# Slot accounting for the shared ring of weight loads and the split tiles that `turn` places in it

A Trainium2 kernel in Tile, reviewed for correctness before it was run.

## The reference

~~~python
import jax
import jax.numpy as jnp
from jax import lax
import numpy as np
D_MODEL = 2048
BATCH = 1
SEQ = 256
DEPTH = 2
MLSTM_HEADS = 4
MLSTM_V_DIM = D_MODEL // (2 * MLSTM_HEADS)
MLSTM_QK_DIM = MLSTM_V_DIM // 2
MLSTM_CHUNK = 64
CONV_WIDTH = 4
HEAD_DIM = 64
ATTN_HEADS = D_MODEL // (2 * HEAD_DIM)
KV_HEADS = 4
WINDOW = 128
ATTN_BLOCK = WINDOW
D_FF = 4 * D_MODEL
NORM_EPS = 1e-6
N_MOD = 6
MLSTM_QK_W = MLSTM_HEADS * MLSTM_QK_DIM
MLSTM_V_W = MLSTM_HEADS * MLSTM_V_DIM
ATTN_Q_W = ATTN_HEADS * HEAD_DIM
ATTN_KV_W = KV_HEADS * HEAD_DIM
D_MIX = MLSTM_V_W + ATTN_Q_W
IN_SIZES = (MLSTM_QK_W, MLSTM_QK_W, MLSTM_V_W, MLSTM_V_W, MLSTM_HEADS, MLSTM_HEADS, ATTN_Q_W, ATTN_KV_W, ATTN_KV_W)
D_IN = sum(IN_SIZES)
kernel_name = 'hymba_mlstm_swa_sink_alibi_sandwich_adaln'
def rms_norm(x, g):
    xf = x.astype(jnp.float32)
    y = xf * lax.rsqrt(jnp.mean(xf * xf, axis=-1, keepdims=True) + NORM_EPS)
    return (y * g.astype(jnp.float32)).astype(x.dtype)
def causal_depthwise_conv(x, w, b):
    y = lax.conv_general_dilated(
        x, w[:, None, :].astype(x.dtype), window_strides=(1,),
        padding=((CONV_WIDTH - 1, 0),), dimension_numbers=('NWC', 'WIO', 'NWC'),
        feature_group_count=x.shape[-1])
    return y + b.astype(x.dtype)
def mlstm_chunkwise(q, k, v, i_pre, f_pre):
    B, S, H, Dk = q.shape
    Dv = v.shape[-1]
    L = MLSTM_CHUNK
    NC = S // L
    q = q.reshape(B, NC, L, H, Dk) * (Dk ** -0.5)
    k = k.reshape(B, NC, L, H, Dk)
    v = v.reshape(B, NC, L, H, Dv)
    ig = i_pre.reshape(B, NC, L, H)
    b = jnp.cumsum(jax.nn.log_sigmoid(f_pre).reshape(B, NC, L, H), axis=2)
    b_end = b[:, :, -1]
    a = b_end[:, :, None] - b + ig
    m_loc = jnp.max(a, axis=2)
    kw = k * jnp.exp(a - m_loc[:, :, None])[..., None]
    C_loc = jnp.einsum('bclhk,bclhv->bchkv', kw, v)
    n_loc = jnp.sum(kw, axis=2)
    def step(carry, inp):
        C, n, m = carry
        be, ml, Cl, nl = inp
        m_new = jnp.maximum(be + m, ml)
        s_prev = jnp.exp(be + m - m_new)
        s_loc = jnp.exp(ml - m_new)
        C_new = s_prev[..., None, None] * C + s_loc[..., None, None] * Cl
        n_new = s_prev[..., None] * n + s_loc[..., None] * nl
        return (C_new, n_new, m_new), (C, n, m)
    init = (jnp.zeros((B, H, Dk, Dv), q.dtype), jnp.zeros((B, H, Dk), q.dtype), jnp.zeros((B, H), q.dtype))
    xs = tuple(jnp.moveaxis(t, 1, 0) for t in (b_end, m_loc, C_loc, n_loc))
    _, (C_prev, n_prev, m_prev) = lax.scan(step, init, xs)
    C_prev = jnp.moveaxis(C_prev, 0, 1)
    n_prev = jnp.moveaxis(n_prev, 0, 1)
    m_prev = jnp.moveaxis(m_prev, 0, 1)
    causal = jnp.tril(jnp.ones((L, L), dtype=bool))
    Dlog = b[:, :, :, None, :] - b[:, :, None, :, :] + ig[:, :, None, :, :]
    Dlog = jnp.where(causal[None, None, :, :, None], Dlog, -jnp.inf)
    inter = b + m_prev[:, :, None, :]
    m_t = jnp.maximum(inter, jnp.max(Dlog, axis=3))
    Pqk = jnp.exp(Dlog - m_t[:, :, :, None, :]) * jnp.einsum('bcthd,bcshd->bctsh', q, k)
    s_inter = jnp.exp(inter - m_t)
    num = (jnp.einsum('bctsh,bcshv->bcthv', Pqk, v)
           + s_inter[..., None] * jnp.einsum('bcthd,bchdv->bcthv', q, C_prev))
    den = jnp.sum(Pqk, axis=3) + s_inter * jnp.einsum('bcthd,bchd->bcth', q, n_prev)
    h = num / jnp.maximum(jnp.abs(den), jnp.exp(-m_t))[..., None]
    return h.reshape(B, S, H, Dv)
def sliding_window_sink_attention(q, k, v, sinks):
    B, S, Hq, Dh = q.shape
    Hkv = k.shape[2]
    G = Hq // Hkv
    T = ATTN_BLOCK
    NB = S // T
    f32 = jnp.float32
    qb = q.astype(f32).reshape(B, NB, T, Hkv, G, Dh) * (Dh ** -0.5)
    def banded(t):
        tb = t.astype(f32).reshape(B, NB, T, Hkv, Dh)
        prev = jnp.pad(tb, ((0, 0), (1, 0), (0, 0), (0, 0), (0, 0)))[:, :-1]
        return jnp.concatenate([prev, tb], axis=2)
    kb, vb = banded(k), banded(v)
    scores = jnp.einsum('bnqhgd,bnkhd->bnhgqk', qb, kb)
    r = jnp.arange(T)[:, None]
    u = jnp.arange(2 * T)[None, :]
    dist = r + T - u
    key_pos = jnp.arange(NB)[:, None] * T + jnp.arange(2 * T)[None, :] - T
    valid = ((dist >= 0) & (dist < WINDOW))[None] & (key_pos >= 0)[:, None, :]
    slopes = jnp.exp2(-8.0 * (jnp.arange(Hq, dtype=f32) + 1.0) / Hq).reshape(Hkv, G)
    alibi = -slopes[:, :, None, None] * dist.astype(f32)
    scores = jnp.where(valid[None, :, None, None], scores + alibi[None, None], -jnp.inf)
    sink = sinks.astype(f32).reshape(Hkv, G)[None, None, :, :, None, None]
    m = jnp.maximum(jnp.max(scores, axis=-1, keepdims=True), sink)
    p = jnp.exp(scores - m)
    probs = p / (jnp.sum(p, axis=-1, keepdims=True) + jnp.exp(sink - m))
    out = jnp.einsum('bnhgqk,bnkhd->bnqhgd', probs, vb)
    return out.reshape(B, S, Hq, Dh)
def token_mixer(h, w_in, conv_w, conv_b, b_i, b_f, g_mlstm_head, g_attn_out, attn_sinks, w_out):
    B, S, _ = h.shape
    f32 = jnp.float32
    proj = h @ w_in
    offs = [int(o) for o in np.cumsum(IN_SIZES)[:-1]]
    q_m, k_m, v_m, o_m, i_pre, f_pre, q_a, k_a, v_a = jnp.split(proj, offs, axis=-1)
    qk = jax.nn.silu(causal_depthwise_conv(jnp.concatenate([q_m, k_m], axis=-1), conv_w, conv_b))
    q_m, k_m = jnp.split(qk, 2, axis=-1)
    hm = mlstm_chunkwise(
        q_m.reshape(B, S, MLSTM_HEADS, MLSTM_QK_DIM).astype(f32),
        k_m.reshape(B, S, MLSTM_HEADS, MLSTM_QK_DIM).astype(f32),
        v_m.reshape(B, S, MLSTM_HEADS, MLSTM_V_DIM).astype(f32),
        (i_pre + b_i).astype(f32), (f_pre + b_f).astype(f32))
    hm = rms_norm(hm, g_mlstm_head) * jax.nn.sigmoid(o_m.reshape(B, S, MLSTM_HEADS, MLSTM_V_DIM).astype(f32))
    hm = hm.reshape(B, S, MLSTM_V_W).astype(h.dtype)
    ha = sliding_window_sink_attention(
        q_a.reshape(B, S, ATTN_HEADS, HEAD_DIM),
        k_a.reshape(B, S, KV_HEADS, HEAD_DIM),
        v_a.reshape(B, S, KV_HEADS, HEAD_DIM), attn_sinks)
    ha = rms_norm(ha.reshape(B, S, ATTN_Q_W), g_attn_out).astype(h.dtype)
    return jnp.concatenate([hm, ha], axis=-1) @ w_out
def squared_relu_mlp(h, w_up, w_down):
    return jnp.square(jax.nn.relu(h @ w_up)) @ w_down
def setup_inputs(seed: int = 0) -> dict:
    key = jax.random.key(seed)
    ks = jax.random.split(key, 24)
    nrm = jax.random.normal
    L = DEPTH
    def gain(k, shape):
        return 1.0 + 0.05 * nrm(k, shape, jnp.float32)
    return {
        'x': nrm(ks[0], (BATCH, SEQ, D_MODEL), jnp.float32),
        'c': nrm(ks[1], (BATCH, D_MODEL), jnp.float32),
        'w_ada': 0.5 * D_MODEL ** -0.5 * nrm(ks[2], (L, D_MODEL, N_MOD * D_MODEL), jnp.float32),
        'b_ada': 0.02 * nrm(ks[3], (L, N_MOD * D_MODEL), jnp.float32),
        'g_pre_mix': gain(ks[4], (L, D_MODEL)),
        'g_post_mix': gain(ks[5], (L, D_MODEL)),
        'g_pre_mlp': gain(ks[6], (L, D_MODEL)),
        'g_post_mlp': gain(ks[7], (L, D_MODEL)),
        'w_in': D_MODEL ** -0.5 * nrm(ks[8], (L, D_MODEL, D_IN), jnp.float32),
        'conv_w': CONV_WIDTH ** -0.5 * nrm(ks[9], (L, CONV_WIDTH, 2 * MLSTM_QK_W), jnp.float32),
        'conv_b': 0.02 * nrm(ks[10], (L, 2 * MLSTM_QK_W), jnp.float32),
        'b_i': 0.1 * nrm(ks[11], (L, MLSTM_HEADS), jnp.float32),
        'b_f': jnp.linspace(3.0, 6.0, MLSTM_HEADS, dtype=jnp.float32)[None, :] + 0.1 * nrm(ks[12], (L, MLSTM_HEADS), jnp.float32),
        'g_mlstm_head': gain(ks[13], (L, MLSTM_HEADS, MLSTM_V_DIM)),
        'g_attn_out': gain(ks[14], (L, ATTN_Q_W)),
        'attn_sinks': 0.5 * nrm(ks[15], (L, ATTN_HEADS), jnp.float32),
        'w_out': D_MIX ** -0.5 * nrm(ks[16], (L, D_MIX, D_MODEL), jnp.float32),
        'w_up': D_MODEL ** -0.5 * nrm(ks[17], (L, D_MODEL, D_FF), jnp.float32),
        'w_down': D_FF ** -0.5 * nrm(ks[18], (L, D_FF, D_MODEL), jnp.float32),
    }
def reference(x, c, w_ada, b_ada, g_pre_mix, g_post_mix, g_pre_mlp, g_post_mlp, w_in, conv_w, conv_b,
              b_i, b_f, g_mlstm_head, g_attn_out, attn_sinks, w_out, w_up, w_down):
    c_act = jax.nn.silu(c)
    for l in range(DEPTH):
        mod = c_act @ w_ada[l] + b_ada[l]
        shift_a, scale_a, gate_a, shift_m, scale_m, gate_m = [m[:, None, :] for m in jnp.split(mod, N_MOD, axis=-1)]
        h = rms_norm(x, g_pre_mix[l]) * (1.0 + scale_a) + shift_a
        y = token_mixer(h, w_in[l], conv_w[l], conv_b[l], b_i[l], b_f[l], g_mlstm_head[l],
                        g_attn_out[l], attn_sinks[l], w_out[l])
        x = x + gate_a * rms_norm(y, g_post_mix[l])
        h = rms_norm(x, g_pre_mlp[l]) * (1.0 + scale_m) + shift_m
        y = squared_relu_mlp(h, w_up[l], w_down[l])
        x = x + gate_m * rms_norm(y, g_post_mlp[l])
    return x
_drawn_inputs = setup_inputs
def setup_inputs(seed=0):
    import zlib
    import numpy as np
    out = dict(_drawn_inputs(seed))
    spreads = {}
    factors = {'g_post_mlp': 2.854,
     'conv_b': 8.0,
     'b_i': 64.0,
     'g_mlstm_head': 21.615,
     'g_attn_out': 11.638,
     'g_post_mix': 2.751,
     'attn_sinks': 3.57}
    for name, (base, spread) in spreads.items():
        noise = np.random.default_rng([zlib.crc32(name.encode()), seed]).standard_normal(out[name].shape)
        drawn = base * np.exp(spread * noise) if base else spread * noise
        out[name] = jnp.asarray(drawn.astype(out[name].dtype))
    for name, factor in factors.items():
        out[name] = (out[name] * factor).astype(out[name].dtype)
    return out
~~~

## The kernel before

This version deadlocked:

~~~text
DeadlockException: Deadlock detected!
Tile hi96_0_3637 (needed by I-3673, InstActivation from kernel.py::225) is waiting for a slot of tag 'raw' of pool 'raw' (bufs=6); all of that tag's slots are held by raw120_3557, raw121_3559, raw122_3582, raw123_3600, raw124_3655, raw125_3671.
If the tiles on a line above must be live at the same time, raise bufs= for their tag or give some of them another tag.
  line 1282, in kernel: with _tile.TileContext(nc) as tc:
~~~

Parts that the change does not touch are left out, as marked.

~~~python
from contextlib import ExitStack, nullcontext
import concourse.bass as bass
import concourse.tile as tile
from concourse import mybir
from concourse._compat import with_exitstack
F32 = mybir.dt.float32
F32R = mybir.dt.float32r
BF16 = mybir.dt.bfloat16
I32 = mybir.dt.int32
AF = mybir.ActivationFunctionType
ALU = mybir.AluOpType
AX = mybir.AxisListType
PSUM = bass.MemoryType.PSUM
P = 128
D = 2048
KT = D // P
S = 256
DEPTH = 2
EPS = 1e-6
NH = 4
DK = 128
DV = 256
BIG = 1e30
NL = 234
O_GPM, O_GPL, O_CW, O_CB, O_GM, O_GA, O_SK, O_BI = 0, 16, 32, 64, 72, 80, 88, 104
O_BA, O_GQM, O_GQL = 106, 202, 218
NCOL = DEPTH * NL
K_ID, K_DIST, K_CAUS = 0, 128, 512
NCONST = 640
@with_exitstack
def hymba_kernel(ctx: ExitStack, tc: tile.TileContext, x_d, c_d, cols_d, cons_d, wada_d,
                 wst_d, wsu_d, win_d, wg_d, wout_d, wup_d, wdn_d, out_d):
    nc = tc.nc
    G = nc.gpsimd
    strict = {"on": False, "last": {}}
    class Engine:
        def __init__(self, engine):
            self.engine = engine
        def __getattr__(self, name):
            make = getattr(self.engine, name)
            last = strict["last"].get(self)
            if not strict["on"] and last is None:
                return make
            def pinned(*args, **kw):
                if not strict["on"]:
                    with tc.issue_after(last):
                        return make(*args, **kw)
# ... lines 48 to 51 left out
    V, A, T = Engine(nc.vector), Engine(nc.scalar), Engine(nc.tensor)
    def pool(name, bufs=1, **kw):
        return ctx.enter_context(tc.tile_pool(name=name, bufs=bufs, **kw))
    cp = pool("const")
    xp = pool("xres")
    rawp = pool("raw", bufs=6)
    hip = pool("whi", bufs=4)
    lop = pool("wlo", bufs=4)
# ... lines 60 to 68 left out
    x = xp.tile([P, 2, D], F32, name="x")
    cols = cp.tile([P, NCOL], F32, name="cols")
    cons = cp.tile([P, NCONST], F32, name="cons")
    cact = cp.tile([P, D], F32, name="cact")
    zrow = cp.tile([4, P], F32, name="zrow")
    orow = cp.tile([4, P], F32, name="orow")
# ... lines 75 to 77 left out
    eps = cp.tile([P, 1], F32, name="eps")
# ... lines 79 to 81 left out
    YW = 2 * (DV + 1)
    CH = [slice(c * 512, (c + 1) * 512) for c in range(4)]
    TK = [slice(0, P), slice(P, S)]
    def ytile(name):
        return yp.tile([P, YW], F32, tag="y", name=name)[:, 0:512]
    def both_parts(name):
        return htp.tile([P, 4, 2, S], F32R, tag="ht", name=name)
    def square_sum(src, acc, name, **kw):
        jk = jkp.tile([P, 512], BF16, tag="jk", name=name)
        return A.activation(jk[:, :src.shape[-1]], src, AF.Square, accum_out=acc, **kw).ins
    def lcol(l, off, n):
        base = l * NL + off
        return cols[:, base:base + n]
    hold = {"hi": None, "lo": None, "ada": None}
    def rsqrt(ssq, n_over, n, name):
        v, y, t = [smp.tile([P, n], F32, tag=f"rs_{a}", name=f"{name}_{a}") for a in "vyt"]
# ... lines 98 to 106 left out
    def rsqrt_one(ssq, n_over, name, between=None):
        h, y, t = [smp.tile([P, 1], F32, tag=f"rs_{a}", name=f"{name}_{a}") for a in "vyt"]
        A.activation(y, ssq, AF.Sqrt, bias=eps, scale=1.0 / n_over)
        V.tensor_scalar(h, ssq, -0.5 / n_over, -0.5 * EPS, ALU.mult, ALU.add)
        if between is not None:
            between()
        V.reciprocal(y, y)
# ... lines 114 to 116 left out
    SHA, SCA, GTA, SHM, SCM, GTM = range(6)
# ... lines 118 to 122 left out
    def weave(ws, *segments):
        at = {}
        for ads, start, upto in segments:
            for k, a in enumerate(ads):
                at.setdefault(start + int(k * (upto - start) / len(ads)), []).append(a)
        for n, w in enumerate(ws):
            plan.append(w)
            plan.extend(at.pop(n, []))
        assert not at
    UV0, UKV, UQ0, UQ1, UQM, UKM, UV1, UO0, UO1 = range(9)
    FIRST = (UV0, UKV, UQ0, UQ1)
    NUP = (4, 2)
    LAST = (0, 1, 2, 3)
    for l in range(DEPTH):
# ... lines 137 to 139 left out
        else:
            mix_w = sum((ins[u] for u in range(9) if u not in FIRST), [])
        mix_w += [h for c in range(4) for h in halves("out", l, c, wout_d[l, c])]
        ups = [halves("up", l, u, wup_d[l, u]) for u in range(16)]
        dns = [[("w", [(("dn", l, (e, c)), 0)], wdn_d[l, e, c]) for c in range(4)] for e in range(8)]
        mlp_w = []
        for e in range(8):
            mlp_w += sum(ups[max(2 * e + 2, NUP[l]):2 * e + 3], []) + dns[e] + sum(ups[max(2 * e + 3, NUP[l]):2 * e + 4], [])
        n0 = len(mix_w)
        if l == 0:
            for e in range(8):
                plan += ada_items(l, (SCA, SHA), e, e + 1)
                plan.append(("w", [(("in", l, u), 2 * e) for u in FIRST], wst_d[e]))
            ada = ada_items(0, (SCM, SHM))
            weave(mix_w, (ada_items(0, (GTA,)), 0, 8), (ada[:10], 8, n0 - 2))
            plan += [ups[u][0] for u in range(4)]
            for e, (a0, a1) in zip(range(4, 8), ((10, 11), (11, 12), (12, 14), (14, 16))):
                plan += ada[a0:a1]
                plan.append(("w", [(("up", l, u), 2 * e) for u in LAST], wsu_d[e - 4]))
            weave(mlp_w, (ada_items(0, (GTM,)) + ada_items(1, (SCA, SHA)) + ada_items(1, (SCM,)), 2, 50))
        else:
            weave(mix_w, (ada_items(1, (GTA,)), 3, 12), (ada_items(1, (SHM,)), 12, n0 - 3))
            weave([ups[u][h] for h in range(2) for u in range(2)] + mlp_w, (ada_items(1, (GTM,)), 4, 40))
    loads, subs, ada_fifo = [], [], []
    for it in plan:
        for h in range(2):
            if it[0] == "a":
                _, l, v, jp = it
                ada_fifo.append((len(loads), l, v, 2 * jp + h))
                loads.append(wada_d[l, v, 2 * jp + h])
            else:
                nb = len(it[1])
                blocks = [(it[1][0][0], it[1][0][1] + 4 * h)] if nb == 1 else it[1][nb // 2 * h:nb // 2 * (h + 1)]
                w = 4 // len(blocks)
                for i, (unit, kt) in enumerate(blocks):
                    subs += [(len(loads), unit, kt + k, w * i + k) for k in range(0, w, 2)]
                loads.append(it[2][h])
    LA, RING, AHEAD = 2, 4, 5
    raws, splits, elsewhere = {}, {}, {}
    st = {"load": 0, "split": 0, "mm": 0, "ahead": LA + 1}
    modc = [colp.tile([P, 6, KT], F32, name=f"modc{l}") for l in range(DEPTH)]
    modn = {}
    def load_to(n):
        while st["load"] <= min(n, len(loads) - 1):
            k = st["load"]
            raw = rawp.tile([P, 2048], F32, tag="raw", name=f"raw{k}")
            nc.sync.dma_start(raw, loads[k])
            raws[k] = raw
            st["load"] += 1
    def behind(what):
        return tc.issue_after(hold[what]) if hold[what] is not None else nullcontext()
    def ada_op():
        k, l, v, j = ada_fifo.pop(0)
        load_to(k + AHEAD)
        w = raws[k]
        with behind("ada"):
            V.scalar_tensor_tensor(w, w, 1.0, cact, ALU.mult, ALU.mult, accum_out=modc[l][:, v, j:j + 1])
        n = modn[l, v] = modn.get((l, v), 0) + 1
        gate = v in (GTA, GTM)
        if n % (KT if gate else 2):
            return
        j0 = 0 if gate else n - 2
        m = modc[l][:, v, j0:n]
        V.tensor_tensor(m, m, lcol(l, O_BA + 16 * v + j0, n - j0), ALU.add)
        if v in (SCA, SCM):
            g = lcol(l, (O_GPM if v == SCA else O_GPL) + j0, n - j0)
            V.scalar_tensor_tensor(m, m, 1.0, g, ALU.add, ALU.mult)
        if gate:
            V.tensor_tensor(m, m, lcol(l, O_GQM if v == GTA else O_GQL, KT), ALU.mult)
    def ada_until(l, *vs, n=KT):
        while any(modn.get((l, v), 0) < n for v in vs):
            ada_op()
    def split_hi():
        s = st["split"]
        n, unit, kt, k0 = subs[s]
        while ada_fifo and ada_fifo[0][0] < n - 3:
            ada_op()
        load_to(n + AHEAD)
        raw = raws[n][:, k0 * 512:(k0 + 2) * 512].rearrange("p (a b) -> p a b", a=2)
        if s in elsewhere:
            hi, lo = elsewhere.pop(s)()
        else:
            hi = hip.tile([P, 2, 512], F32R, tag="whi", name=f"whi{s}")
            lo = lop.tile([P, 2, 512], F32R, tag="wlo", name=f"wlo{s}")
        with behind("hi"):
            A.activation(hi, raw, AF.Copy)
        splits[s] = (unit, kt, hi, lo, raw)
    def split_lo():
        s = st["split"]
        n = subs[s][0]
        unit, kt, hi, lo, raw = splits[s]
        if ada_fifo and ada_fifo[0][0] < n:
            ada_op()
        with behind("lo"):
            V.tensor_tensor(lo, raw, hi.bitcast(F32), ALU.subtract)
        splits[s] = (unit, kt, hi, lo)
        st["split"] += 1
    def split():
        split_hi()
        split_lo()
    def split_to(n):
        while st["split"] < min(n, len(subs)):
            split()
    def prefill(n=LA):
        split_to(st["mm"] + n)
    def take():
        s = st["mm"]
        st["mm"] += 1
        return splits.pop(s)
    class Task:
        def __init__(self, gen):
            self.gen, self.done = gen, False
            tasks.append(self)
        def advance(self):
            try:
# ... lines 255 to 258 left out
        def finish(self):
            n = 0
            while not self.done:
                n += 1
                assert n < 500
                self.advance()
                if n > 3:
# ... lines 266 to 268 left out
    def side():
        for t in list(tasks):
            if not t.done:
                t.advance()
    def xalloc(name):
        live["x"] += 1
        assert live["x"] <= 4, name
        return ps_x.tile([P, 512], F32, tag="x", name=name)
    def xdone(n=1):
        live["x"] -= n
    class Unit:
        def __init__(self, name, unit, nk, act, body, spare=False, banks=2):
# ... lines 281 to 284 left out
            else:
                self.ps = [ps_mm.tile([P, 512], F32, tag="mm", name=f"{name}_{b}") for b in range(banks)]
        def mm(self, slab, **kw):
            unit, kt0, hi, lo = slab
            assert unit == self.unit, (unit, self.unit)
            for k in range(2):
                xh, xl = self.act(kt0 + k)
                self.body(self, xh, xl, hi[:, k, :], lo[:, k, :], kt0 + k, **kw)
        def slabs(self, n):
            for _ in range(n):
                prefill(st["ahead"])
                side()
                self.mm(take())
# ... lines 298 to 305 left out
        def two_slabs(self, slabs, tok, parts=(0, 1)):
            for late in parts:
                for unit, kt0, hi, lo in slabs:
                    assert unit == self.unit
                    for k in range(2):
                        h, l_ = [a[:, TK[tok]] for a in self.act(kt0 + k)]
                        wh, wl = hi[:, k, :], lo[:, k, :]
                        self.products(self.ps[tok], tok, ((l_, wh),) if late else ((h, wh), (h, wl)), kt0 + k)
        def run(self, deep=0):
            self.slabs(self.nk // 2 - deep)
            for _ in range(deep):
                st["ahead"] += 1
                self.slabs(1)
            st["ahead"] = LA + 1
            return self.ps
        def products(self, o, b, pairs, kt):
            last = kt == self.nk - 1
            for i, (a, w) in enumerate(pairs):
                T.matmul(o, a, w, start=not self.started[b], stop=last and i == 2, skip_group_check=True)
                self.started[b] = True
    def body_xs(u, xh, xl, wh, wl, kt, toks=(0, 1)):
        for tok in toks:
            h, l_ = xh[:, TK[tok]], xl[:, TK[tok]]
            pairs = ((h, wh), (l_, wh), (h, wl)) if len(toks) > 1 else ((h, wh), (h, wl), (l_, wh))
            u.products(u.ps[tok], tok, pairs, kt)
    def body_ws(u, xh, xl, wh, wl, kt):
# ... lines 332 to 335 left out
    ONES = [(j, w) for j in range(4) for w in (1, 0)]
    TWOS = [(j + k, w) for j in (0, 2) for w in (1, 0) for k in range(2)]
# ... lines 338 to 355 left out
    def gate_rows(l, v):
        while modn.get((l, v), 0) < KT or live["x"] > 3:
            yield
        ps = xalloc(f"psg{l}_{v}")
        T.transpose(ps[0:KT, 0:P], modc[l][:, v, :], ident)
        row = smp.tile([P, 4, P], F32, tag="hf", bufs=2, name=f"grow{l}_{v}")[0:KT, 0, :]
        V.tensor_copy(row, ps[0:KT, 0:P])
        xdone()
        dr = drp.tile([KT, P], F32, tag="gdr", name=f"gdr{l}_{v}")
        nc.sync.dma_start(dr, row)
        gp = gpp.tile([P, D], F32, tag="gp", name=f"gp{l}_{v}")
        nc.sync.dma_start(gp, dr.rearrange("a b -> (a b)").partition_broadcast(P))
        gps[l, v] = gp
    class PreNorm:
# ... lines 370 to 372 left out
        def gain(self, tok, between=None):
            tot = smp.tile([P, 1], F32, tag="ssq1", name=f"sst{self.tag}_{tok}")
            V.tensor_reduce(tot, self.ssy[:, tok, :], AX.X, ALU.add)
            return rsqrt_one(tot, D, f"rp{self.tag}_{tok}", between)
        def sums_of(self, tok):
            if tok not in self.sums:
                self.sums[tok] = smp.tile([P, 3, 4], F32, tag="sums", name=f"sums{self.tag}_{tok}")
# ... lines 380 to 391 left out
        def squares(self, tok):
            return smp.tile([P, 4], F32, tag="ssq4", name=f"sq{self.tag}_{tok}")
        def root(self, tok, sq):
            ssq = smp.tile([P, 1], F32, tag="ssq1", name=f"ssq{self.tag}_{tok}")
            V.tensor_reduce(ssq, sq, AX.X, ALU.add)
            self.r[tok] = rsqrt_one(ssq, D, f"rn{self.tag}_{tok}")
        def root_after(self, tok, r):
            q = smp.tile([P, 3], F32, tag="sums3", name=f"sum3{self.tag}_{tok}")
            v = smp.tile([P, 1], F32, tag="ssq1", name=f"ssq{self.tag}_{tok}")
            V.tensor_reduce(q, self.sums[tok], AX.X, ALU.add)
            V.tensor_scalar(v, q[:, 2:3], r, q[:, 1:2], ALU.mult, ALU.add)
            V.scalar_tensor_tensor(v, v, r, q[:, 0:1], ALU.mult, ALU.add)
            V.tensor_scalar(v, v, 0.0, 1.0 / D, ALU.max, ALU.mult)
            self.r[tok] = rsqrt_one(v, 1, f"rn{self.tag}_{tok}")
        def scale(self, tok, chunks, by=(1, 3)):
# ... lines 407 to 418 left out
        def group(self, g, tok):
# ... lines 420 to 423 left out
            def scaled(ks):
                for k in ks:
                    A.activation(hf[:, k, :], ps[:, k * P:(k + 1) * P], AF.Identity, bias=mods[k][1], scale=mods[k][0])
                if 3 in ks:
                    xdone()
            return (lambda: scaled((0, 1)), lambda: scaled((2, 3)), lambda: A.activation(hh, hf, AF.Copy),
                    lambda: V.tensor_tensor(hl, hf, hh.bitcast(F32), ALU.subtract))
        def whole_group(self, g, tok):
            for f in self.group(g, tok):
                f()
        def begin(self, g, tok):
            tag, l = self.tag, self.l
            ada_until(l, self.vsc, self.vsh, n=4 * g + 4)
            if g not in self.groups:
                self.groups[g] = both_parts(f"ht{tag}_{g}")
            hh, hl = [self.groups[g][:, :, a, TK[tok]] for a in range(2)]
            mods = [[modc[l][:, v, kt:kt + 1] for v in (self.vsc, self.vsh)] for kt in range(4 * g, 4 * g + 4)]
            return hh, hl, mods, smp.tile([P, 4, P], F32, tag="hf", bufs=2, name=f"hf{tag}_{g}_{tok}")
# ... lines 442 to 453 left out
        def modulate(self, e, xnT, hfp):
            tag, l, g = self.tag, self.l, e // 2
            ada_until(l, self.vsc, self.vsh, n=2 * e + 2)
            if g not in self.groups:
                self.groups[g] = both_parts(f"ht{tag}_{g}")
            hh, hl = [self.groups[g][:, 2 * (e % 2):2 * (e % 2) + 2, a, :] for a in range(2)]
            hf = hfp.tile([P, 2, S], F32, tag="r", name=f"hfs{tag}_{e}")
# ... lines 461 to 465 left out
                    A.activation(hf[:, k, :], src, AF.Identity, bias=sc, scale=gc)
                else:
                    V.tensor_scalar(hf[:, k, :], src, gc, sc, ALU.mult, ALU.add)
            A.activation(hh, hf, AF.Copy)
            V.tensor_tensor(hl, hf, hh.bitcast(F32), ALU.subtract)
        def __call__(self, kt):
            t = self.groups[kt // 4][:, kt % 4]
            return t[:, 0, :], t[:, 1, :]
        def both(self, kt):
            return self.groups[kt // 4][:, kt % 4].rearrange("p a t -> p (a t)")
    def in_ht(t):
        v = t.rearrange("p (a k) b s -> p a k (b s)", a=2)
        return v[:, 0], v[:, 1]
    def in_s(tiles):
        return [t.rearrange("p (k b) s -> p k (b s)", k=2) for t in tiles]
    def spread(s0, places, later, at):
        for i, t in enumerate(places):
            elsewhere[s0 + 1 + i] = lambda t=t: t
        for i, f in enumerate(later):
            elsewhere[s0 + 8 + at + i] = f
    def idle_products(w, n):
        ps = xalloc(f"idle{st['mm']}")
        for _ in range(n):
            T.matmul(ps, w[:, 0, 0:P], w[:, 1, :], start=True, stop=True)
        xdone()
    def turn(units, evac, early, waste, nrm, make, fixed, pauses, staged=None):
        s0 = st["mm"]
        for i in fixed:
            t = rawp.tile([P, 4, 2, S], F32R, tag="raw", name=f"hi{s0}_{i}")
            elsewhere[s0 + 8 + i] = lambda t=t: in_ht(t)
        units[0].slabs(1)
        split_to(s0 + 7)
        ready = max(fixed) + 1
        rest = []
        for i, u in enumerate(units[1:]):
            if early is not None and i == 3:
                early(0)
            side()
            rest.append((u, take()))
            u.mm(rest[-1][1], toks=(0,))
            split_to(s0 + 8 + min(ready, i + 1))
        strict["on"] = True
        for u, slab in rest[:5]:
            u.mm(slab, toks=(1,))
        evac(0)
        r0 = nrm.gain(0, lambda: nrm.branch(0, 3, waste(0)))
        if ready < 4:
            split_hi()
        nrm.root_after(0, r0)
        nrm.step(0, 0, r0)
        nrm.scale(0, (0,), ())
        if early is not None:
            early(1, 1)
        nrm.step(1, 0, r0)
        nrm.scale(0, (1,), ())
        if ready < 4:
            split_lo()
            split_hi()
            split_lo()
        steps = nrm.group(0, 0)
        for u, slab in rest[5:6]:
            u.mm(slab, toks=(1,))
        for f in steps[:3]:
            f()
        if early is not None:
            early(1, 2)
        steps[3]()
        steps = nrm.group(1, 0)
        for u, slab in rest[6:]:
            u.mm(slab, toks=(1,))
        evac(1)
# ... lines 537 to 541 left out
        steps[0]()
        r1 = nrm.gain(1, lambda: nrm.branch(1, 3, waste(1)))
        steps[1]()
        steps[2]()
        nrm.root_after(1, r1)
        split_hi()
        nrm.step(0, 1, r1)
        nrm.scale(1, (0,), ())
        steps[3]()
        split_lo()
        steps = nrm.group(0, 1)
        unit.two_slabs(four[2:], 0, (1,))
        idle_products(four[0][2], pauses[1])
        for f in steps[:3]:
            f()
        nrm.step(1, 1, r1)
        nrm.scale(1, (1,), ())
        steps[3]()
        steps = nrm.group(1, 1)
        unit.two_slabs(four[:2], 1)
        split_hi()
        split_lo()
        for f in steps:
            f()
        for tok, r in ((0, r0), (1, r1)):
            for c in (2, 3):
                nrm.step(c, tok, r)
        unit.two_slabs(four[2:], 1)
        units = [unit]
        strict["on"] = False
        hold["hi"], hold["lo"], hold["ada"] = [strict["last"][e] for e in (A, V, V)]
        for tok in range(2):
            nrm.scale(tok, range(2, 4))
        if staged:
            order, wide, small, done = staged
            xnT = {g: wide.tile([P, 4, S], F32, tag="sl", name=f"xnT{nrm.tag}_{g}") for g in (2, 3)}
            for tok in range(2):
                nrm.turn_in(xnT, tok, 2)
            strict["last"].clear()
            for m in make[1:]:
                units.append(m())
                units[-1].slabs(4)
            for e in range(4, 8):
                nrm.modulate(e, xnT, small)
                for u in order:
                    units[u].slabs(1)
                    if e == 7 and u < 3:
                        done(u, units[u])
            return units
        for g in (2, 3):
            for tok in range(2):
                nrm.whole_group(g, tok)
        strict["last"].clear()
        for m in make[1:]:
            units.append(m())
            units[-1].slabs(4)
        return units
    crow = gpp.tile([P, D], F32, tag="gp", name="crow")[0:1, :]
# ... lines 600 to 613 left out
    for l in range(DEPTH):
        L = str(l)
        def unit(u, body, nm, spare=False):
            return Unit(f"{nm}{L}", ("in", l, u), KT, hT, body, spare)
        if l == 0:
            with tc.tile_pool(name="start", bufs=1) as stp, tc.tile_pool(name="start2", bufs=2) as stp2:
                xnT = [stp.tile([P, 4, S], F32, name=f"xnT{g}") for g in range(4)]
# ... lines 621 to 631 left out
        qkp = mix.enter_context(tc.tile_pool(name="qk" + L, bufs=3))
        vp = mix.enter_context(tc.tile_pool(name="v" + L, bufs=1))
        tp = mix.enter_context(tc.tile_pool(name="tmp" + L, bufs=2))
        fl = {}
        def walloc(name, count=1):
            live["w"] += count
            assert live["w"] <= 7, name
            return tp.tile([P, 384], F32, tag="w", bufs=7, name=name)
        def talloc(name):
            live["t"] += 1
            assert live["t"] <= 3, name
            return tp.tile([P, 2, S], F32, tag="t2k", bufs=3, name=name)
        ha = {}
        kaT = vp.tile([P, 2, S], F32, name=f"kaT{L}")
        vat = vp.tile([P, 2, S], F32, name=f"vat{L}")
        ssa = smp.tile([P, 2, 4], F32, tag="ssa", name=f"ssa{L}")
        mx, nm, sm, es = [vp.tile([P, 16, 2], F32, name=f"{n}{L}") for n in ("mx", "nm", "sm", "es")]
# ... lines 649 to 654 left out
        def evac_qa(un, u):
            live["q"] += 1
            qa = qkp.tile([P, 4, S], F32, tag="qk", name=f"qa{L}_{u}")
# ... lines 658 to 665 left out
        def swa_pair(h, po):
# ... lines 667 to 676 left out
            for a, g in enumerate(heads):
                V.scalar_tensor_tensor(s[a], dist, -(2.0 ** (-8.0 * (g + 1) / 16.0)), pss[a][:, 0:384],
                                       ALU.mult, ALU.add)
                xdone()
                V.tensor_reduce(mx[:, g, 0:1], s[a][:, 0:P], AX.X, ALU.max)
                V.tensor_reduce(mx[:, g, 1:2], s[a][:, P:384], AX.X, ALU.max)
                V.tensor_scalar(nm[:, g, :], mx[:, g, :], sk[:, g:g + 1], -1.0, ALU.max, ALU.mult)
            yield
            for a, g in enumerate(heads):
# ... lines 686 to 689 left out
            for a, g in enumerate(heads):
                while live["x"] > 3:
                    yield
                pt = xalloc(f"pt{L}_{g}")
# ... lines 694 to 707 left out
        def swa_out(g, po):
# ... lines 709 to 718 left out
            for b in range(2):
                if i == 0:
                    ha[u, b] = ytile(f"ha{L}_{u}_{b}")
                o = ha[u, b].rearrange("p (a i d) -> p i a d", a=2, i=2)[:, i]
                out.append(o)
                V.tensor_tensor(o.rearrange("p a (h d) -> p a h d", h=2),
                                po[:, b * 256:b * 256 + 256].rearrange("p (a h d) -> p a h d", a=2, h=2),
# ... lines 726 to 728 left out
            for b in range(2):
                jk = jkp.tile([P, 512], BF16, tag="jk", name=f"jka{L}_{g}_{b}")
# ... lines 731 to 733 left out
        def swa():
            while ("qa", 0) not in fl or "kv" not in fl:
                yield
            pairs = [8 * u + 2 * i + b for u in range(2) for i in range(2) for b in range(2)]
            fly, nxt, outs, po = [], 0, [], None
            while nxt < 8 or fly or outs:
                for f in list(fly):
                    try:
                        next(f[0])
                    except StopIteration:
                        fly.remove(f)
                        live["q"] -= f[1] % 4 == 3
                        if f[1] % 2:
                            outs.append(swa_out(f[1] // 2, f[2]))
                            po = None
                for o in list(outs):
                    try:
                        next(o)
                    except StopIteration:
                        outs.remove(o)
                ok = nxt < 8 and len(fly) < 3 and ("qa", nxt // 4) in fl
                if ok and nxt % 2 == 0:
                    ok = po is None and live["x"] <= 1
                    if ok:
                        po = xalloc(f"po{L}_{nxt // 2}")
                if ok and live["x"] <= 2 and live["w"] <= 5 and po is not None:
                    f = (swa_pair(pairs[nxt], po), nxt, po)
                    next(f[0])
                    fly.append(f)
                    nxt += 1
                yield
            sst = smp.tile([P, 2], F32, tag="ssq2", name=f"ssat{L}")
# ... lines 766 to 773 left out
        def conv_silu(ps, u, out_scale):
            while live["q"] > 2:
                yield
            live["q"] += 1
            z = qkp.tile([P, 4, S], F32, tag="qk", name=f"z{L}_{u}")
            for j in range(4):
# ... lines 780 to 786 left out
                yield
            while live["t"] > 1:
                yield
            sg = [talloc(f"e{L}_{u}_{hlf}") for hlf in range(2)]
# ... lines 791 to 798 left out
        wg = tp.tile([P, KT, 8], F32, tag="wg", bufs=1, name=f"wg{L}")
        wgh = tp.tile([P, KT, 8], F32R, tag="wgh", bufs=1, name=f"wgh{L}")
        wgl = tp.tile([P, KT, 8], F32R, tag="wgl", bufs=1, name=f"wgl{L}")
        gc = vp.tile([P, 20], F32, name=f"gc{L}")
        mp = vp.tile([4, 1], F32, name=f"mp{L}")
        def gates():
            nc.sync.dma_start(wg, wg_d[l])
            A.activation(wgh, wg, AF.Copy)
            V.tensor_tensor(wgl, wg, wgh.bitcast(F32), ALU.subtract)
            while "gates" not in fl or live["x"] > 3:
                yield
            psg = xalloc(f"psgate{L}")
            for kt in range(KT):
                xh, xl = hT(kt)
                for i, (w, a) in enumerate(((wgh, xh), (wgh, xl), (wgl, xh))):
                    T.matmul(psg[0:8, 0:S], w[:, kt, :], a, start=kt == 0 and i == 0,
                             stop=kt == KT - 1 and i == 2)
            yield
            while live["t"] > 2:
                yield
            r1 = smp.tile([P, 2, S], F32, tag="hf", bufs=2, name=f"rows1{L}")
            r2 = smp.tile([P, 2, S], F32, tag="hf", bufs=2, name=f"rows2{L}")
# ... lines 821 to 826 left out
            yield
            while live["x"] > 3:
                yield
            psf = xalloc(f"psf{L}")
            T.matmul(psf[0:4, 0:S], ident[0:8, 4:8], both, start=True, stop=True)
            V.tensor_copy(fg, psf[0:4, 0:S])
            xdone()
            V.scalar_tensor_tensor(t1, fg, -1.0, fg, ALU.mult, ALU.min)
            yield
            A.activation(t1, t1, AF.Exp)
# ... lines 837 to 844 left out
            V.tensor_tensor(lf, lf, t1, ALU.subtract)
            V.scalar_tensor_tensor(lf, fg, 0.0, lf, ALU.min, ALU.subtract)
            for c in range(2):
                V.tensor_tensor_scan(bc[:, TK[c]], orow, lf[:, TK[c]], 0.0, ALU.mult, ALU.add)
# ... lines 849 to 851 left out
            V.tensor_scalar(ub[:, TK[0]], u_[:, TK[0]], bc[:, P - 1:P], None, ALU.add)
            V.tensor_tensor_scan(g_[:, TK[0]], zrow, u_[:, TK[0]], 0.0, ALU.add, ALU.max)
            V.tensor_tensor(mp, bc[:, P - 1:P], g_[:, P - 1:P], ALU.add)
            V.tensor_tensor_scan(g_[:, TK[1]], zrow, u_[:, TK[1]], mp, ALU.add, ALU.max)
            V.tensor_tensor(m_, bc, g_, ALU.add)
            yield
            A.activation(emm, m_, AF.Exp, scale=-1.0)
            yield
            while live["x"] > 3:
                yield
            psc = xalloc(f"pscol{L}")
# ... lines 863 to 869 left out
        frs = vp.tile([P, NH, 2], F32, name=f"frs{L}")
        def head(tok, h):
            return va[tok, h // 2][:, h % 2, 0:DV]
        def evac_v(ps, u):
            for tok in range(2):
                v_ = yp.tile([P, YW], F32, tag="y", name=f"va{L}_{tok}_{u}").rearrange("p (h d) -> p h d", h=2)
# ... lines 876 to 879 left out
        def mlstm_weights(h):
# ... lines 881 to 894 left out
            yield
            while live["x"] > 3:
                yield
            pq = xalloc(f"pq{L}_{h}")
# ... lines 899 to 905 left out
        def mlstm_w():
            while "g" not in fl or ("z", 1) not in fl:
                yield
            for h in range(NH):
                while live["x"] > 3 or live["w"] > 5:
                    yield
                yield from mlstm_weights(h)
            live["q"] -= 2
        def mlstm_out():
            while ("E", NH - 1) not in fl or (1, 1) not in va or "swa" not in fl:
                yield
            for h in range(NH):
                while live["x"] > 2:
                    yield
                ssm = smp.tile([P, 2], F32, tag="ssm", name=f"ssm{L}_{h}")
                rd = smp.tile([P, 2], F32, tag="rd", name=f"rd{L}_{h}")
# ... lines 922 to 928 left out
                dn = smp.tile([P, 2], F32, tag="dn", name=f"dn{L}_{h}")
                for c in range(2):
                    V.tensor_copy(dn[:, c:c + 1], pn[c][:, DV:DV + 1])
                V.scalar_tensor_tensor(dn, dn, -1.0, dn, ALU.mult, ALU.max)
                for c in range(2):
                    V.tensor_tensor(dn[:, c:c + 1], dn[:, c:c + 1], gc[:, 12 + 4 * c + h:13 + 4 * c + h], ALU.max)
                V.reciprocal(rd, dn)
                yield
# ... lines 937 to 944 left out
        def ogate(ps, u):
            while live["t"] > 1:
                yield
            sg = [talloc(f"og{L}_{u}_{tok}") for tok in range(2)]
            for tok in range(2):
                A.activation(sg[tok], pair(ps[tok]), AF.Sigmoid)
            yield
            while ("hm", 2 * u + 1) not in fl:
                yield
            for tok in range(2):
# ... lines 955 to 960 left out
        def concat(i):
            while ("swa" if i < 2 else ("og", i - 2)) not in fl:
                yield
            gains = lcol(l, O_GA + 4 * i, 4) if i < 2 else lcol(l, O_GM + 4 * (i - 2), 4)
# ... lines 965 to 970 left out
            for q in range(2):
                while live["x"] > 3:
                    yield
                ps = xalloc(f"psct{L}_{i}_{q}")
# ... lines 975 to 1014 left out
        uo1.slabs(2)
        tcs.append(Task(concat(1)))
        uo1.slabs(3)
        tcs.append(Task(concat(2)))
        Task(ogate(uo1.ps, 1))
        tcs.append(Task(concat(3)))
        cT = lambda kt: (cg[kt // 4][0][:, kt % 4, :], cg[kt // 4][1][:, kt % 4, :])
        yg = [[None, None] for _ in range(4)]
        ssy = smp.tile([P, 2, 4], F32, tag="ssy", name=f"ssy{L}")
# ... lines 1024 to 1037 left out
        for c in range(4):
            un = Unit(f"op{L}_{c}", ("out", l, c), KT, cT, body_xs)
            if c == 2:
                mlp = ExitStack()
                mlp.enter_context(tc.tile_pool(name="page" + L, bufs=1)).tile([P, 64], F32, name=f"page{L}")
                sp = mlp.enter_context(tc.tile_pool(name="s" + L, bufs=3))
                rp = mlp.enter_context(tc.tile_pool(name="r" + L, bufs=2))
                def s_place(i):
                    return in_s([sp.tile([P, 4, S], F32R, tag=f"s{a}", name=f"hi{L}_{i}{a}") for a in "hl"])
                spread(st["mm"] + 8, [s_place(i) for i in range(3)], [lambda i=i: s_place(3 + i) for i in range(3)], 2)
            if c == 0:
                tcs[0].finish()
# ... lines 1050 to 1060 left out
            if c < 3:
                tes.append(Task(evac_out_task(un.ps, c)))
        for t in tes:
            t.finish()
# ... lines 1065 to 1067 left out
        ssm_ = smp.tile([P, 2, 4], F32, tag="ssy", name=f"ssm_{L}")
        nxt = PreNorm(f"a{l + 1}", l + 1, SCA, SHA, ysum, ssm_) if l + 1 < DEPTH else PreNorm("f", l, 0, 0, ysum, ssm_)
        def s_tiles(u):
            sT_[u] = [sp.tile([P, 4, S], F32R, tag=f"s{a}", name=f"s{a}{L}_{u}") for a in "hl"]
            return sT_[u]
        def evac_up(un, u):
            ps = un.ps
            sh, sl = s_tiles(u)
            for b in range(2):
                r = rp.tile([P, 2, S], F32, tag="r", name=f"r{L}_{u}_{b}")
# ... lines 1078 to 1085 left out
        def evac_up_wide(un, u):
            ps = un.ps
            sh, sl = s_tiles(u)
            for b in range(2):
                r = rp.tile([P, 2, S], F32, tag="r", name=f"r{L}_{u}_{b}")
# ... lines 1091 to 1095 left out
                if un.spare:
                    xdone(2)
                V.scalar_tensor_tensor(r, r, 0.0, r, ALU.max, ALU.mult)
                A.activation(shb, r, AF.Copy)
                V.tensor_tensor(sl[:, 2 * b:2 * b + 2, :], r, shb.bitcast(F32), ALU.subtract)
                yield
        def evac_up_tokens(un, u):
            ps = un.ps
            sh, sl = s_tiles(u)
            for tok in range(2):
                r = rp.tile([P, 2, S], F32, tag="r", name=f"r{L}_{u}_{tok}")
# ... lines 1107 to 1119 left out
        tc.keep_in_program_order(A.activation(smp.tile([P, 1], F32, tag="ssq1", name=f"table{L}"), eps, AF.Sqrt))
        ups = turn([un] * 8, lambda tok: evac_out(un.ps, 3, tok), None, lambda tok: un.ps[tok], hT2,
                   [lambda u=u: Unit(f"up{L}_{u}", ("up", l, u), KT, hT2, body_ws if u else body_xs, u > 1)
                    for u in range(NUP[l])], (0, 1), (5, 5), None if l else (LAST, sp, rp, up_done))
        if l:
# ... lines 1125 to 1132 left out
        def evac_down(ps, e, c, tok, part=0):
# ... lines 1134 to 1138 left out
            if part != 2:
                V.tensor_tensor(yt, yt, ps[tok], ALU.add)
                if e == 7:
                    square_sum(yt, ssm_[:, tok, c:c + 1], f"jkd{L}_{c}_{tok}")
            if e == 7 and part != 1:
                o = yt
                if c == 3:
# ... lines 1146 to 1159 left out
        def down(e, c):
# ... lines 1161 to 1163 left out
            if c == 0:
                tups[2 * e].finish()
                tups[2 * e + 1].finish()
            return Unit(f"dn{L}_{e}_{c}", ("dn", l, (e, c)), 8, hs, body_xs, e > 0 and c < 2)
        for e in range(8):
            if e < 7:
# ... lines 1170 to 1173 left out
            for c in range(4):
                previous, un = un, down(e, c)
                if (e, c) == (7, 3):
                    break
                if l == 0 and (e, c) == (7, 2):
                    continue
                deep = l == 0 and (e, c) == (7, 1)
                if deep:
                    later = [lambda: in_s([sp.tile([P, 4, S], F32R, tag=f"s{a}", name=f"hi0_{a}") for a in "hl"])]
# ... lines 1183 to 1210 left out
def kernel(**inputs):
# ... lines 1212 to 1276 left out
    for name, v in feeds.items():
        v = _np.ascontiguousarray(v)
        arrays[f"in_{name}_dram"] = v
        args.append(nc.dram_tensor(f"in_{name}_dram", v.shape, _mybir.dt.from_np(v.dtype), kind="ExternalInput").ap())
    args.append(nc.dram_tensor("out_0_dram", (2, P, D), _mybir.dt.float32, kind="ExternalOutput").ap())
# ... lines 1282 to 1286 left out
~~~

## The change

The six-slot `raw` pool holds streamed weight loads and also a few hi/lo split tiles that must live through a phase change in `turn`. The code keeps its own list (`ring`) of tiles in slot order and a count (`left`) of uses still to be traced for each. `load_to` stops prefetching while the tile six places back still has uses, and `place` enters a split tile in that order. `turn` then interleaves placing and splitting, so each placed tile is first written before later loads can claim its slot.

~~~diff
--- before.py
+++ after.py
@@ -178,20 +178,32 @@
     raws, splits, elsewhere = {}, {}, {}
     st = {"load": 0, "split": 0, "mm": 0, "ahead": LA + 1}
     modc = [colp.tile([P, 6, KT], F32, name=f"modc{l}") for l in range(DEPTH)]
     modn = {}
+    ring, left = [], {}
+    for n, *_ in subs:
+        left[n] = left.get(n, 0) + 1
+    for n, *_ in ada_fifo:
+        left[n] = 1
     def load_to(n):
-        while st["load"] <= min(n, len(loads) - 1):
+        while st["load"] <= min(n, len(loads) - 1) and not (len(ring) >= 6 and left[ring[-6]]):
             k = st["load"]
+            ring.append(k)
             raw = rawp.tile([P, 2048], F32, tag="raw", name=f"raw{k}")
             nc.sync.dma_start(raw, loads[k])
             raws[k] = raw
             st["load"] += 1
+    def place(name):
+        assert not left[ring[-6]]
+        ring.append(name)
+        left[name] = 1
+        return in_ht(rawp.tile([P, 4, 2, S], F32R, tag="raw", name=name))
     def behind(what):
         return tc.issue_after(hold[what]) if hold[what] is not None else nullcontext()
     def ada_op():
         k, l, v, j = ada_fifo.pop(0)
         load_to(k + AHEAD)
+        left[k] -= 1
         w = raws[k]
         with behind("ada"):
             V.scalar_tensor_tensor(w, w, 1.0, cact, ALU.mult, ALU.mult, accum_out=modc[l][:, v, j:j + 1])
         n = modn[l, v] = modn.get((l, v), 0) + 1
@@ -214,8 +226,9 @@
         n, unit, kt, k0 = subs[s]
         while ada_fifo and ada_fifo[0][0] < n - 3:
             ada_op()
         load_to(n + AHEAD)
+        left[n] -= 1
         raw = raws[n][:, k0 * 512:(k0 + 2) * 512].rearrange("p (a b) -> p a b", a=2)
         if s in elsewhere:
             hi, lo = elsewhere.pop(s)()
         else:
@@ -489,22 +502,30 @@
             T.matmul(ps, w[:, 0, 0:P], w[:, 1, :], start=True, stop=True)
         xdone()
     def turn(units, evac, early, waste, nrm, make, fixed, pauses, staged=None):
         s0 = st["mm"]
-        for i in fixed:
-            t = rawp.tile([P, 4, 2, S], F32R, tag="raw", name=f"hi{s0}_{i}")
-            elsewhere[s0 + 8 + i] = lambda t=t: in_ht(t)
         units[0].slabs(1)
+        ready = max(fixed) + 1
+        rest, places = [], list(fixed)
+        def next_place():
+            if places:
+                n = places.pop(0)
+                p = place(f"hi{s0}_{n}")
+                elsewhere[s0 + 8 + n] = lambda: p
+        split_to(s0 + 6)
+        next_place()
         split_to(s0 + 7)
-        ready = max(fixed) + 1
-        rest = []
         for i, u in enumerate(units[1:]):
             if early is not None and i == 3:
                 early(0)
             side()
             rest.append((u, take()))
             u.mm(rest[-1][1], toks=(0,))
-            split_to(s0 + 8 + min(ready, i + 1))
+            if i < ready:
+                if i % 2 == 0:
+                    split_to(s0 + 8 + i)
+                    next_place()
+                split_to(s0 + 9 + i)
         strict["on"] = True
         for u, slab in rest[:5]:
             u.mm(slab, toks=(1,))
         evac(0)
@@ -566,8 +587,10 @@
         for tok, r in ((0, r0), (1, r1)):
             for c in (2, 3):
                 nrm.step(c, tok, r)
         unit.two_slabs(four[2:], 1)
+        for n in fixed:
+            left[f"hi{s0}_{n}"] = 0
         units = [unit]
         strict["on"] = False
         hold["hi"], hold["lo"], hold["ada"] = [strict["last"][e] for e in (A, V, V)]
         for tok in range(2):
~~~

## The check

The check is the build for the chip, then a run in the instruction-level simulator with its race detector on. The run must end, and the outputs must be finite and agree with the reference within bounds. The ways it can end:

A. it passes
B. a data race: two accesses to the same memory (SBUF, PSUM or DRAM) that nothing orders, a PSUM bank conflict among them
C. a semaphore race: a wait that different increments can meet, or an increment or clear that is not ordered with a wait and can change what the wait sees
D. deadlock or hang: instructions wait on each other for ever, whether the build finds the cycle, the simulator stops, or the run times out
E. NaN or inf turns up in an output or on the way
F. wrong values: finite, but they differ from the reference by more than the check allows
G. a read of memory that was never written or still holds another tile's data, or an access out of bounds
H. the build refuses the kernel: no space, an operand or instruction that the hardware rules do not allow, or a check of the builder such as low-precision accumulation
I. the chip stops the program with an error

## The review, before the run

**Raw slots, first turn of layer 0 (highest risk).** Tile grants slots at first write, in code order. A tile is therefore safe if at most five earlier `raw` tiles still have uses that come later in the code.

Here `s0=96`. Subs 96–103 read loads 116–119, two subs per load. Subs 104,105 read 120 and subs 106,107 read 121. The last earlier ada loads, 114 and 115, are consumed during splits 96 and 97.

- Split 98 calls `load_to(122)`, which issues 121 and 122. Split 100 issues 123.
- After `split_to(s0 + 6)`, `ring[-6]` is 118 with `left` 0, so the assert in `place` holds and hi96_0 enters.
- Split 102 asks for load 124. `ring[-6]` is 119 with two uses left, so it is blocked.
- At i=0, split 103 empties 119 and hi96_1 enters. Split 104 asks for 124 and is blocked by 120. It then writes hi96_0 into the slot 118 gave up.
- At i=1, split 105 is still blocked by 120, then writes hi96_1.
- Split 106 issues 124, and 125 waits on 121. Split 108 issues 125.

The first-write order is 123, hi96_0, hi96_1, 124, which equals the ring order. The old cycle, with raw120–raw125 all resident before hi96_0, cannot form.

The instruction ids in the old message (raw124 at 3655, raw125 at 3671) fit sub 102 being split inside `turn`. So no earlier deep prefill has moved past `s0 + 6` and broken the assert.

**The other turns.** `next_place` is called at most three times: before the loop, at i=0 and at i=2. The caller for the layer change is not shown. Its single `hi0_` tile suggests `fixed=(1, 2, 3)`.

With loads L.. starting at `s0`, the asserts see L+2, L+3 and L+4, each emptied just before. First writes come at subs s0+9, s0+10 and s0+11, and L+8 stays blocked until L+5 is empty. A deep run over four slabs ends at s0+6 at most. Layer 1's MLP turn repeats the two-place trace with no ada nearby.

**Blocked loads against `raws[n]`.** An unconsumed ada load blocks from a+6. The `while` in `split_hi` leaves a ≥ n-3, so n is always resident. In the staged part `ada_until` reaches loads 139 and 145 when 140 and 146 are already loaded, so no KeyError follows.

**Placed tiles still in use.** hi96_0 blocks only load 128, while the turn reads up to 122. `left[f"hi{s0}_{n}"] = 0` follows the last `two_slabs`, so every reader in `four` is already traced. The next load waits on Tile's release.

**Count dropped before the last read.** `left[n]` falls in `split_hi`, while `split_lo` reads raw later. No load whose `ring[-6]` is n is traced between them here, because the ada head (128) is beyond n. Tile would still order the reuse.

**Other pools.** `whi` holds 100–103; 109 reuses 100 after `rest[:5]`. The `s` tiles for 106–108 reuse those of 97–99, whose token-1 products come earlier. Both orders are valid.

**Shapes and binding.** `[P, 4, 2, S]` in F32R is 8192 bytes, equal to `[P, 2048]` F32. `in_ht` gives two `[P, 2, 512]` halves, each written before use. `lambda: p` binds per call of `next_place`.

**Numerics and PSUM.** Products, order of accumulation and PSUM use are unchanged; only prefetch depth and tracing positions move. Tile still derives the semaphores from the accesses.

**Least trust.** The layer-change `turn` deserves the least trust, since its `fixed` and prefill depth are hidden. Beyond that, no code after the old deadlock point was simulated in the version before.

Chances: A 78%, B 2%, C 1%, D 9%, E 1%, F 3%, G 2%, H 4%, I 0%.

Forecast: A.

## The result

The version read memory that it had not written, or went out of bounds.

~~~text
RuntimeError: Attempt to read data for sbuf tensor htm0_1_3805 (id: 574) accessed memory that's potentially conflicting with
  - ct0_1_2869 (line 88, id: 398)
~~~

## The repair

A later version passed the same check. Against the failing version:

~~~diff
--- before.py
+++ after.py
@@ -553,23 +553,23 @@
         steps[3]()
         steps = nrm.group(1, 0)
         for u, slab in rest[6:]:
             u.mm(slab, toks=(1,))
         evac(1)
         unit = make[0]()
         four = [take() for _ in range(4)]
         unit.two_slabs(four[:2], 0)
         idle_products(four[0][2], pauses[0])
-        unit.two_slabs(four[2:], 0, (0,))
         steps[0]()
         r1 = nrm.gain(1, lambda: nrm.branch(1, 3, waste(1)))
         steps[1]()
         steps[2]()
+        unit.two_slabs(four[2:], 0, (0,))
         nrm.root_after(1, r1)
         split_hi()
         nrm.step(0, 1, r1)
         nrm.scale(1, (0,), ())
         steps[3]()
         split_lo()
         steps = nrm.group(0, 1)
         unit.two_slabs(four[2:], 0, (1,))
         idle_products(four[0][2], pauses[1])
~~~

## Which parts matter

Each of these was run through the same check:

- only the part of the repair at lines 562 to 562 (from `unit.two_slabs(four[2:], 0, (0,))`) of the failing version: gave wrong values ("output 0 (1, 256, 2048): relative error 1.257e-01 (under 2e-2 is asked for); farthest at (0, 9, 777): -1.6989972591400146 for 1.0335344076156616")
- only the part of the repair at lines 567 to 567 (from `nrm.root_after(1, r1)`) of the failing version: read memory that it had not written, or went out of bounds, as before

## Why

**The fault.** In the failing version, line 562, inside `turn`, is `unit.two_slabs(four[2:], 0, (0,))`. It multiplies activations that the code has not yet produced.

`two_slabs` with `parts=(0,)` issues the pairs `((h, wh), (h, wl))`. Here `h` is the hi half of the activations, cut to `TK[0]`. A plan item with one block that starts at kt 0, as here, gives its first load kt 0–3 and its second kt 4–7, two kt per slab. The slabs in `four` therefore start at kt 0, 2, 4 and 6, and `four[2:]` covers kt 4–7.

`PreNorm.__call__` looks these up in `self.groups[kt // 4]`, which is group 1. That tile is made in `begin` by `both_parts(f"ht{tag}_{g}")`, and its name matches the `htm0_1` of the message.

The hi half of group 1 for token half 0 is written by the third function of `nrm.group(1, 0)`, `lambda: A.activation(hh, hf, AF.Copy)`. That function is `steps[2]`. The order in the code is:

1. `steps = nrm.group(1, 0)` returns the four functions without calling them.
2. `unit.two_slabs(four[:2], 0)` reads group 0, which the earlier steps have written.
3. `unit.two_slabs(four[2:], 0, (0,))` reads the hi half of group 1.
4. `steps[0]()`, `steps[1]()` and `steps[2]()` run, and the last of them writes that half.

Tile orders accesses as the code traces them, so no earlier write exists for the matmul to wait on. The later ACTIVATE is made to wait for the matmul instead. `strict` pins what `V`, `A` and `T` each issue to code order and cannot turn this round.

The bytes still belonged to an earlier tile of tag `ht`. The message names it `ct0_1`, made at line 88, the `return` of `both_parts`. The simulator refused the read.

**Not from the change.** The three hunks above this place add 12, 1 and 8 lines, so line 562 is line 541 of the version before, inside the gap 537–541. The diff does not touch it. The earlier version stopped on a deadlock while it was built, so the simulator never reached this read. `ring`, `left`, `place` and the new interleaving removed the deadlock and exposed a fault that was already there.

**The repair.** It moves the one call to just after `steps[2]()`. There `h` is written, and `steps` still belongs to group (1, 0). The lo half is written by `steps[3]()`, still ahead of `two_slabs(four[2:], 0, (1,))`.

The runs of the parts show that both halves of the move are needed:

- Removing the early call alone ended the read error, but the hi products for kt 4–7 were then missing. The run gave wrong values, relative error 1.257e-01, farthest at row 9, which lies in token half 0. This half ends the refused read without supplying the products.
- Adding the later call alone left the early read in place and failed as before.

Together the two halves are a cure. The removal-only run got as far as comparing outputs, so this call was the only read of that kind that stopped it.

**Not settled.** Nothing shown tells how Tile gave an address to a tile whose first access is a read, or why the build let it through. The body of `group` before its returned functions is left out.

## On a chip

Yes, by the code's order: the matmul would take whatever bytes the slot held, such as those of `ct0_1`, as activations for kt 4–7 of token half 0, and the sums would be wrong. Nothing shown says that the chip detects such a read, and no chip run is shown.

## The review in hindsight

The faulty call stood in lines 537 to 541, which were left out, so missing the line itself is no reproach.

The printed code still allowed the deduction. `unit.two_slabs(four[2:], 0, (1,))` is printed, and it issues only the lo product. The matching part `(0,)` for token half 0 appears nowhere below the gap, so it had to be inside the gap or absent. `steps[0]()` to `steps[2]()`, which produce its operand, are printed below the gap. Either way the kernel was wrong.

The review closed initialisation with "`in_ht` gives two `[P, 2, 512]` halves, each written before use". That covers the placed weight tiles only. Under "Other pools" it followed `whi` and `s`, and never paired the matmuls on the `ht` activation tiles with the steps that write them.

Its `raw` slot trace agrees with the run, which got past the build without the old deadlock. It also wrote that "no code after the old deadlock point was simulated in the version before", which is exactly where the fault lay. It still gave G only 2%.

## What to carry to other kernels

A version that stops at the build proves nothing about its later data flow, so when a deadlock is cured, read the code as if it had never run. Where work is cut into closures called later, pair each read with the closure that writes its operand and compare their places in code order. Tile orders accesses as they are traced, and a read traced before its write gets no protection. Where a product is split into parts, find every part: dropping the early one here only exchanged a read error for wrong values.
